# Reordering of layer 0's early projection units, eviction sequence and engine issue windows around the start of the mixer

A Trainium2 kernel in Tile, reviewed for correctness before it was run.

## The reference

~~~python
import jax, jax.numpy as jnp
from jax import lax
import numpy as np
D_MODEL = 1024
BATCH = 1
SEQ = 256
DEPTH = 2
CHUNK = 64
Q_BLOCK = 128
MLA_HEADS = 8
Q_LORA = 384
KV_LORA = 256
QK_NOPE = 64
QK_ROPE = 32
V_HEAD = 64
ROPE_THETA = 10000.0
MLSTM_HEADS = 8
MLSTM_HEAD_DIM = 64
MLSTM_W = MLSTM_HEADS * MLSTM_HEAD_DIM
MLSTM_CONV = 4
D_FF = 2816
FFN_CONV = 3
MLA_W = MLA_HEADS * V_HEAD
IN_SIZES = (Q_LORA, KV_LORA, QK_ROPE,
            MLSTM_W, MLSTM_W, MLSTM_W, MLSTM_W,
            MLSTM_HEADS, MLSTM_HEADS,
            D_MODEL, D_MODEL)
IN_COLS = sum(IN_SIZES)
kernel_name = "hybrid_mla_mlstm_convffn_adaln"
def _rmsnorm(x, w, eps=1e-6):
    x32 = x.astype(jnp.float32)
    y = x32 * lax.rsqrt(jnp.mean(x32 * x32, axis=-1, keepdims=True) + eps)
    return y.astype(x.dtype) * w
def _rope(x, positions):
    half = x.shape[-1] // 2
    inv = ROPE_THETA ** (-jnp.arange(half, dtype=jnp.float32) / half)
    ang = positions.astype(jnp.float32)[..., None] * inv
    if x.ndim == 4:
        ang = ang[:, :, None, :]
    cos = jnp.cos(ang).astype(x.dtype)
    sin = jnp.sin(ang).astype(x.dtype)
    x1, x2 = x[..., :half], x[..., half:]
    return jnp.concatenate([x1 * cos - x2 * sin, x2 * cos + x1 * sin], axis=-1)
def _causal_dwconv(x, w, b):
    k_w, ch = w.shape
    y = lax.conv_general_dilated(
        x, w[:, None, :].astype(x.dtype), window_strides=(1,),
        padding=[(k_w - 1, 0)], dimension_numbers=("NWC", "WIO", "NWC"),
        feature_group_count=ch)
    return y + b
def _mla_attention(q_nope, q_rope, k_nope, k_rope, v):
    s_len = q_nope.shape[1]
    scale = (QK_NOPE + QK_ROPE) ** -0.5
    outs = []
    for qb in range(s_len // Q_BLOCK):
        s0, e = qb * Q_BLOCK, (qb + 1) * Q_BLOCK
        sc = (jnp.einsum("bqhd,bkhd->bhqk", q_nope[:, s0:e], k_nope[:, :e])
              + jnp.einsum("bqhr,bkr->bhqk", q_rope[:, s0:e], k_rope[:, :e]))
        sc = sc.astype(jnp.float32) * scale
        q_chunk = (s0 + jnp.arange(Q_BLOCK)) // CHUNK
        k_chunk = jnp.arange(e) // CHUNK
        sc = jnp.where(k_chunk[None, :] <= q_chunk[:, None], sc, -jnp.inf)
        p = jax.nn.softmax(sc, axis=-1).astype(v.dtype)
        outs.append(jnp.einsum("bhqk,bkhd->bqhd", p, v[:, :e]))
    return jnp.concatenate(outs, axis=1)
def _mlstm_chunkwise(q, k, v, i_pre, log_f):
    bsz, s_len, nh, dk = q.shape
    dv = v.shape[-1]
    L = CHUNK
    nc = s_len // L
    f32 = jnp.float32
    def to_chunks(a):
        return jnp.moveaxis(a.astype(f32).reshape((bsz, nc, L) + a.shape[2:]), 1, 0)
    xs = tuple(to_chunks(a) for a in (q, k, v, i_pre, log_f))
    causal = jnp.tril(jnp.ones((L, L), dtype=bool))
    def step(carry, inp):
        C, n, m = carry
        qc, kc, vc, ic, fc = inp
        b = jnp.cumsum(fc, axis=1).transpose(0, 2, 1)
        ih = ic.transpose(0, 2, 1)
        log_d = jnp.where(causal, b[..., :, None] - b[..., None, :] + ih[..., None, :], -jnp.inf)
        log_inter = b + m[..., None]
        m_t = jnp.maximum(log_inter, jnp.max(log_d, axis=-1))
        w_intra = jnp.exp(log_d - m_t[..., None])
        w_inter = jnp.exp(log_inter - m_t)
        s = jnp.einsum("bthd,bshd->bhts", qc, kc) * w_intra
        num = (jnp.einsum("bhts,bshv->bhtv", s, vc)
               + w_inter[..., None] * jnp.einsum("bhvk,bthk->bhtv", C, qc))
        den = s.sum(-1) + w_inter * jnp.einsum("bhk,bthk->bht", n, qc)
        h = num / jnp.maximum(jnp.abs(den), jnp.exp(-m_t))[..., None]
        b_last = b[..., -1]
        log_w = b_last[..., None] - b + ih
        m_new = jnp.maximum(b_last + m, jnp.max(log_w, axis=-1))
        w_s = jnp.exp(log_w - m_new[..., None])
        decay = jnp.exp(b_last + m - m_new)
        C = decay[..., None, None] * C + jnp.einsum("bhs,bshv,bshk->bhvk", w_s, vc, kc)
        n = decay[..., None] * n + jnp.einsum("bhs,bshk->bhk", w_s, kc)
        return (C, n, m_new), h.transpose(0, 2, 1, 3)
    init = (jnp.zeros((bsz, nh, dv, dk), f32), jnp.zeros((bsz, nh, dk), f32),
            jnp.zeros((bsz, nh), f32))
    _, hs = lax.scan(step, init, xs)
    return jnp.moveaxis(hs, 0, 1).reshape(bsz, s_len, nh, dv).astype(v.dtype)
def _mixer(h, positions, w_in, q_norm_w, kv_norm_w, w_uq, w_ukv, conv_w, conv_b,
           gate_b, head_norm_w, w_br_mla, w_br_mlstm, w_out):
    bsz, s_len, _ = h.shape
    split_at = [int(s) for s in np.cumsum(IN_SIZES)[:-1]]
    proj = h @ w_in
    c_q, c_kv, k_rope, q_m, k_m, v_m, o_m, i_m, f_m, g_mla, g_mlstm = jnp.split(proj, split_at, axis=-1)
    q = (_rmsnorm(c_q, q_norm_w) @ w_uq).reshape(bsz, s_len, MLA_HEADS, QK_NOPE + QK_ROPE)
    q_nope, q_rope = q[..., :QK_NOPE], _rope(q[..., QK_NOPE:], positions)
    kv = (_rmsnorm(c_kv, kv_norm_w) @ w_ukv).reshape(bsz, s_len, MLA_HEADS, QK_NOPE + V_HEAD)
    k_nope, v = kv[..., :QK_NOPE], kv[..., QK_NOPE:]
    k_rope = _rope(k_rope, positions)
    y_mla = _mla_attention(q_nope, q_rope, k_nope, k_rope, v).reshape(bsz, s_len, MLA_W)
    qk = jax.nn.silu(_causal_dwconv(jnp.concatenate([q_m, k_m], axis=-1), conv_w, conv_b))
    q_m, k_m = jnp.split(qk, 2, axis=-1)
    i_pre, f_pre = jnp.split(jnp.concatenate([i_m, f_m], axis=-1) + gate_b, 2, axis=-1)
    hd = (bsz, s_len, MLSTM_HEADS, MLSTM_HEAD_DIM)
    hm = _mlstm_chunkwise(q_m.reshape(hd), k_m.reshape(hd) * (MLSTM_HEAD_DIM ** -0.5),
                          v_m.reshape(hd), i_pre.astype(jnp.float32),
                          jax.nn.log_sigmoid(f_pre.astype(jnp.float32)))
    hm = _rmsnorm(hm, head_norm_w.reshape(MLSTM_HEADS, MLSTM_HEAD_DIM))
    y_mlstm = jax.nn.sigmoid(o_m) * hm.reshape(bsz, s_len, MLSTM_W)
    merged = (jax.nn.sigmoid(g_mla) * (y_mla @ w_br_mla)
              + jax.nn.sigmoid(g_mlstm) * (y_mlstm @ w_br_mlstm))
    return merged @ w_out
def _conv_ffn(h, w_up, conv_w, conv_b, w_down):
    u = _causal_dwconv(h @ w_up, conv_w, conv_b)
    a, val = jnp.split(u, 2, axis=-1)
    return (jax.nn.gelu(a) * val) @ w_down
def setup_inputs(seed: int = 0) -> dict:
    key = jax.random.key(seed)
    ks = jax.random.split(key, 32)
    f32 = jnp.float32
    def nrm(k, shape, scale):
        return jax.random.normal(k, shape, f32) * scale
    def gain(k, shape):
        return 1.0 + 0.02 * jax.random.normal(k, shape, f32)
    offsets = jax.random.randint(ks[2], (BATCH, 1), 0, 4096, dtype=jnp.int32)
    positions = offsets + jnp.arange(SEQ, dtype=jnp.int32)[None, :]
    gate_b = jnp.concatenate([
        0.1 * jax.random.normal(ks[12], (DEPTH, MLSTM_HEADS), f32),
        3.0 + 3.0 * jax.random.uniform(ks[13], (DEPTH, MLSTM_HEADS), f32)], axis=-1)
    return {
        "x": nrm(ks[0], (BATCH, SEQ, D_MODEL), 1.0),
        "c": nrm(ks[1], (BATCH, D_MODEL), 1.0),
        "positions": positions,
        "ada_w": nrm(ks[3], (DEPTH, D_MODEL, 6 * D_MODEL), 0.5 * D_MODEL ** -0.5),
        "ada_b": nrm(ks[4], (DEPTH, 6 * D_MODEL), 0.02),
        "norm_mix_w": gain(ks[5], (DEPTH, D_MODEL)),
        "w_in": nrm(ks[6], (DEPTH, D_MODEL, IN_COLS), D_MODEL ** -0.5),
        "q_norm_w": gain(ks[7], (DEPTH, Q_LORA)),
        "kv_norm_w": gain(ks[8], (DEPTH, KV_LORA)),
        "w_uq": nrm(ks[9], (DEPTH, Q_LORA, MLA_HEADS * (QK_NOPE + QK_ROPE)), Q_LORA ** -0.5),
        "w_ukv": nrm(ks[10], (DEPTH, KV_LORA, MLA_HEADS * (QK_NOPE + V_HEAD)), KV_LORA ** -0.5),
        "mlstm_conv_w": nrm(ks[11], (DEPTH, MLSTM_CONV, 2 * MLSTM_W), MLSTM_CONV ** -0.5),
        "mlstm_conv_b": nrm(ks[14], (DEPTH, 2 * MLSTM_W), 0.02),
        "mlstm_gate_b": gate_b,
        "mlstm_head_norm_w": gain(ks[15], (DEPTH, MLSTM_W)),
        "w_br_mla": nrm(ks[16], (DEPTH, MLA_W, D_MODEL), MLA_W ** -0.5),
        "w_br_mlstm": nrm(ks[17], (DEPTH, MLSTM_W, D_MODEL), MLSTM_W ** -0.5),
        "w_out": nrm(ks[18], (DEPTH, D_MODEL, D_MODEL), D_MODEL ** -0.5),
        "norm_ffn_w": gain(ks[19], (DEPTH, D_MODEL)),
        "ffn_w_up": nrm(ks[20], (DEPTH, D_MODEL, 2 * D_FF), D_MODEL ** -0.5),
        "ffn_conv_w": nrm(ks[21], (DEPTH, FFN_CONV, 2 * D_FF), FFN_CONV ** -0.5),
        "ffn_conv_b": nrm(ks[22], (DEPTH, 2 * D_FF), 0.02),
        "ffn_w_down": nrm(ks[23], (DEPTH, D_FF, D_MODEL), D_FF ** -0.5),
        "final_norm_w": gain(ks[24], (D_MODEL,)),
    }
def reference(x, c, positions, ada_w, ada_b, norm_mix_w, w_in, q_norm_w, kv_norm_w,
              w_uq, w_ukv, mlstm_conv_w, mlstm_conv_b, mlstm_gate_b, mlstm_head_norm_w,
              w_br_mla, w_br_mlstm, w_out, norm_ffn_w, ffn_w_up, ffn_conv_w, ffn_conv_b,
              ffn_w_down, final_norm_w):
    c_act = jax.nn.silu(c)
    for l in range(DEPTH):
        mod = (c_act @ ada_w[l] + ada_b[l])[:, None, :]
        sh1, sc1, g1, sh2, sc2, g2 = jnp.split(mod, 6, axis=-1)
        h = _rmsnorm(x, norm_mix_w[l]) * (1 + sc1) + sh1
        x = x + g1 * _mixer(h, positions, w_in[l], q_norm_w[l], kv_norm_w[l], w_uq[l], w_ukv[l],
                            mlstm_conv_w[l], mlstm_conv_b[l], mlstm_gate_b[l],
                            mlstm_head_norm_w[l], w_br_mla[l], w_br_mlstm[l], w_out[l])
        h = _rmsnorm(x, norm_ffn_w[l]) * (1 + sc2) + sh2
        x = x + g2 * _conv_ffn(h, ffn_w_up[l], ffn_conv_w[l], ffn_conv_b[l], ffn_w_down[l])
    return _rmsnorm(x, final_norm_w)
_drawn_inputs = setup_inputs
def setup_inputs(seed=0):
    import zlib
    import numpy as np
    out = dict(_drawn_inputs(seed))
    spreads = {}
    factors = {'norm_mix_w': 8.0,
     'q_norm_w': 8.0,
     'kv_norm_w': 8.0,
     'mlstm_conv_b': 64.0,
     'mlstm_head_norm_w': 8.0,
     'norm_ffn_w': 6.136,
     'ffn_conv_b': 6.438,
     'final_norm_w': 8.469}
    for name, (base, spread) in spreads.items():
        noise = np.random.default_rng([zlib.crc32(name.encode()), seed]).standard_normal(out[name].shape)
        drawn = base * np.exp(spread * noise) if base else spread * noise
        out[name] = __import__('jax').numpy.asarray(drawn.astype(out[name].dtype))
    for name, factor in factors.items():
        out[name] = (out[name] * factor).astype(out[name].dtype)
    return out
~~~

## The kernel before

This version passed the check below.

Parts that the change does not touch are left out, as marked.

~~~python
import math
from contextlib import ExitStack
import numpy as np
import concourse.bacc as bacc
import concourse.bass as bass
import concourse.tile as tile
from concourse import mybir
from concourse.bass_utils import run_bass_kernel_spmd
F32 = mybir.dt.float32
F32R = mybir.dt.float32r
I32 = mybir.dt.int32
AF = mybir.ActivationFunctionType
ALU = mybir.AluOpType
AX = mybir.AxisListType
PSUM = bass.MemoryType.PSUM
P = 128
T = 256
D = 1024
KB = D // P
DEPTH = 2
NH = 8
DFF = 2816
FB = DFF // P
EPS = 1e-6
BIG = float(2.0 ** 100)
_OFF = {}
_n = 0
for _k, _w in (("nm", 8), ("adab", 48), ("nf", 8), ("qn", 3), ("kvn", 2), ("cw", 32), ("cb", 8), ("hn", 4),
               ("fcw", 132), ("fcb", 44), ("gb", 1), ("fin", 8)):
    _OFF[_k] = _n
    _n += _w
NPP = _n
NPP_FIRST = 24
TWO_PI = 2.0 * math.pi
def _top_bits(v, bits):
    return math.floor(v * 2.0 ** bits) / 2.0 ** bits
C_HI = math.fmod(2.0 ** 16 / TWO_PI, 1.0)
# ... lines 38 to 40 left out
C_MID = math.fmod(2.0 ** 4 / TWO_PI, 1.0)
D1 = _top_bits(C_MID, 11)
D2 = C_MID - D1
PI_A = 6.28125
PI_B = TWO_PI - PI_A
BRANCH_PUMPS = (0, 2, 4, 6)
OUT_PUMPS = ((1, 2, 3, 4, 5), ())
UP_PUMPS = ((4, 6, 8), ())
DOWN_PUMPS = ((2, 2, 2, 2, 2, 1, 1, 1, 1, 1, 1), (1,) * 8)
NORM_AT = 11
EARLY_FILLERS = ((2,), (3,), (), ())
PLAIN_HEADS = (1, 3)
FIRST = (0, 1, 2, 9, 10, 3)
NATIVE = 2
DELAYS = dict(kr=6, c=1, gates=3)
MLA_DELAY = (3, 2)
MASK_SLOTS = (4, 3) + (2,) * 6
LATER = (2, 2, 2, 1)
STEP = 4
class _Part:
    def __init__(self, nk, m):
        self.nk, self.m, self.cut, self.tiles = nk, m, (nk + 1) // 2, []
    def cols(self, i):
        return (self.cut if i == 0 else self.nk - self.cut) * self.m
    def at(self, k, sl):
        i = int(k >= self.cut)
        o = (k - i * self.cut) * self.m
        return self.tiles[i][:, o + sl.start:o + sl.stop]
class _Weights:
    def __init__(self, nc, act, dve, raw, hi, lo, nm, ahead):
        self.act, self.dve = act, dve
        self.nc, self.raw, self.hi, self.lo, self.nm, self.ahead = nc, raw, hi, lo, nm, ahead
        self.list, self.raws, self.parts = [], {}, {}
        self.loaded = self.at = self.n = 0
        self.pieces = []
    def add(self, src, nk, m):
        self.list.append((src, nk, m))
    def load(self, src):
        t = self.raw.tile([P, 1024], F32, name=self.nm("raw"), tag="raw")[:, :src.shape[-1]]
        self.nc.sync.dma_start(t, src)
        return t
    def split(self, r):
        o = STEP * (self.n % 8)
        self.n += 1
        h = self.hi.tile([P, 1024 + 8 * STEP], F32R, name=self.nm("whi"), tag="whi")[:, o:o + r.shape[-1]]
        l = self.lo.tile([P, 1024 + 8 * STEP], F32R, name=self.nm("wlo"), tag="wlo")[:, o:o + r.shape[-1]]
# ... lines 87 to 89 left out
    def load_to(self, n):
        while self.loaded < min(n, len(self.list)):
            src, nk, m = self.list[self.loaded]
            part = _Part(nk, m)
            c0 = 0
            for i in range(2):
                c = part.cols(i)
                part.tiles.append(self.load(src[:, c0:c0 + c]))
                c0 += c
            self.raws[self.loaded] = part
            self.loaded += 1
    def queue_split(self, n):
        if n >= len(self.list) or n in self.parts:
            return
        self.load_to(n + 1)
        src, nk, m = self.list[n]
        raw = self.raws.pop(n)
        hi, lo = _Part(nk, m), _Part(nk, m)
        def piece(i):
            def emit():
                h, l = self.split(raw.tiles[i])
                hi.tiles.append(h)
                lo.tiles.append(l)
            return emit
        self.pieces += [piece(0), piece(1)]
        self.parts[n] = (hi, lo)
    def emit_piece(self):
        if self.pieces:
            self.pieces.pop(0)()
    def flush(self):
        while self.pieces:
            self.emit_piece()
    def take(self):
        n = self.at
        self.queue_split(n)
# ... lines 125 to 129 left out
class _Engine:
    def __init__(self, tc, eng, window):
        self.tc, self.eng, self.window, self.done = tc, eng, window, []
    def __getattr__(self, name):
# ... lines 134 to 143 left out
def hybrid_trunk(ctx, tc, a):
# ... lines 145 to 147 left out
    def pool(name, bufs, space=None):
        if space is None:
            return ctx.enter_context(tc.tile_pool(name=name, bufs=bufs))
        return ctx.enter_context(tc.tile_pool(name=name, bufs=bufs, space=space))
# ... lines 152 to 165 left out
    def bank():
        return psum.tile([P, 512], F32, name=nm("bank"), tag="bank", bufs=8)
    def w256(dt=F32, tag="w256", bufs=8):
        return work.tile([P, T], dt, name=nm(tag), tag=tag, bufs=bufs)
    def w384(tag="w384", bufs=6):
        return work.tile([P, 384], F32, name=nm(tag), tag=tag, bufs=bufs)
    def w512(tag="w512", bufs=4):
        return work.tile([P, 520], F32, name=nm(tag), tag=tag, bufs=bufs)
    def small(n, dt=F32, bufs=12):
        return work.tile([P, n], dt, name=nm("sm"), tag=f"sm{n}", bufs=bufs)
    def u_tile(tag):
        return upool.tile([P, KB, T + 2], F32R, name=nm(tag), tag=tag)
    def v2(t):
        return t.rearrange("p (n t) -> p n t", n=2)
    W = _Weights(nc, act, dve, wraw, whi, wlo, nm, ahead=2)
    sides = []
    background, done = [], set()
    def spawn(g):
        sides.append(g)
    def delayed(n, g):
        for _ in range(n):
            yield
        yield from g
    def advance():
        for g in list(sides):
            try:
                next(g)
            except StopIteration:
                sides.remove(g)
    def drain():
        while sides:
            advance()
    def unit(slots, evict=None, ada=()):
        for i, s in enumerate(slots):
            advance()
            W.emit_piece()
            if i in ada:
                pump()
            s()
        if evict is not None:
            spawn(evict)
    def fm_steps(out, w, h, ks, msl, h0=0, start=True, stop=True):
        wh, wl = w
        hh, hl = h
        for i, k in enumerate(ks):
            first = start and i == 0
            last = stop and i == len(ks) - 1
            pe.matmul(out, wh.at(k, msl), hh[:, h0 + k, :], start=first, stop=False)
            pe.matmul(out, wh.at(k, msl), hl[:, h0 + k, :], start=False, stop=False)
            pe.matmul(out, wl.at(k, msl), hh[:, h0 + k, :], start=False, stop=last)
    def tm_steps(out, w, h, ks, tb, csl, start=True, stop=True):
        wh, wl = w
        hh, hl = h
        tsl = slice(tb * P, tb * P + P)
        for i, k in enumerate(ks):
            first = start and i == 0
            last = stop and i == len(ks) - 1
            pe.matmul(out, hh[:, k, tsl], wh.at(k, csl), start=first, stop=False)
            pe.matmul(out, hl[:, k, tsl], wh.at(k, csl), start=False, stop=False)
            pe.matmul(out, hh[:, k, tsl], wl.at(k, csl), start=False, stop=last)
    def pair_slots(w, h, outs=None, split=False):
        if outs:
            def slot(ks):
                def run():
                    for k in ks:
                        for j in range(2):
                            fm_steps(outs[j], w, h, [k], slice(j * P, (j + 1) * P),
                                     start=k == 0, stop=k == KB - 1)
                return run
            return [slot(range(2 * i, 2 * i + 2)) for i in range(4)], outs
        if split:
            outs = [bank()[:, :T], bank()[:, :T]]
        else:
            b = bank()
            outs = [b[:, :T], b[:, T:2 * T]]
        def slot(j, k0):
            def run():
                fm_steps(outs[j], w, h, range(k0, k0 + 4), slice(j * P, (j + 1) * P),
                         start=k0 == 0, stop=k0 == 4)
            return run
        return [slot(j, k0) for j in range(2) for k0 in (0, 4)], outs
    mod = [const.tile([P, 48], F32, name=f"mod{l}") for l in range(DEPTH)]
    pp = const.tile([P, DEPTH, NPP], F32, name="pp")
    x = const.tile([P, KB, T], F32, name="x")
    sact = const.tile([P, D], F32, name="sact")
    def ppc(l, key, i, p0=0, p1=P):
        o = _OFF[key] + i
        return pp[p0:p1, l, o:o + 1]
    def ada_block(l, ci, tiles):
        raw = tiles.tile([P, D], F32, name=nm("ada"), tag="ada")
        nc.sync.dma_start(raw, a["ada"][l, ci])
# ... lines 257 to 259 left out
    def pump():
        if not background:
            return
        l, ci = background.pop(0)
        ada_block(l, ci, wada)
        s, n_ = ci // 8, 1 if ci // 8 == 5 else 8
        if n_ == 1 or ci % 8 == 7:
            cols = mod[l][:, ci + 1 - n_:ci + 1]
            o = _OFF["adab"] + ci + 1 - n_
            dve.tensor_tensor(cols, cols, pp[:, l, o:o + n_], ALU.add)
            done.add((l, s) if n_ == 8 else (l, s, ci % 8))
            if s == 2:
                dve.tensor_scalar(cols, cols, 0.5, None, ALU.mult)
    setup_stack = ExitStack()
    setup = setup_stack.enter_context(tc.tile_pool(name="setup", bufs=1))
    trig = const.tile([P, T], F32, name="trig")
    trigq = const.tile([P, T], F32, name="trigq")
    csts = const.tile([P, 2], F32, name="csts")
    warm = const.tile([P, 1], F32, name="warm")
    dve.memset(warm, 0.0)
    ones = const.tile([P, P], F32, name="ones")
    dve.memset(ones, 1.0)
    ccol = setup.tile([P, KB], F32, name="ccol")
    nc.sync.dma_start(ccol, a["ccol"])
    cst = const.tile([P, 2 * P], F32, name="cst")
    nc.scalar.dma_start(cst[:, :P], a["cst"][:, :P])
    act.activation(warm, warm, AF.Tanh)
    pos = setup.tile([P, 32], I32, name="pos")
    sign = csts[:, 1:2]
    angle = w256(tag="kr", bufs=1)
    nc.sync.dma_start(x[:, 0:4, :], a["x"][:, 0:4, :])
    nc.sync.dma_start(x[:, 4:8, :], a["x"][:, 4:8, :])
# ... lines 292 to 296 left out
    shares = const.tile([P, 2], F32, name="shares")
    for i, n in enumerate((384, 256)):
        dve.memset(shares[:, i:i + 1], 1.0 / n)
    minus_half = const.tile([P, 1], F32, name="minus_half")
    dve.memset(minus_half, -0.5)
    halfpi = const.tile([P, 1], F32, name="halfpi")
    dve.memset(halfpi, math.pi / 2)
    qscale = 96.0 ** -0.5
    def rotary_angles():
        M0 = 1.5 * 2.0 ** 23
        n = 32
        def wt():
            return setup.tile([P, n], F32, name=nm("rot"))
        def times(out, v, c):
            gp.tensor_scalar(out, v, c, None, ALU.mult)
        def cut_at(out, v, m):
            gp.tensor_scalar(out, v, m, -m, ALU.add, ALU.add)
        def add_times(v, c, w):
            times(t, v, c)
            gp.tensor_tensor(w, w, t, ALU.add)
        def turns(src, c, first=False):
            times(t, src, c)
            cut_at(q, t, M0)
            if first:
                gp.tensor_tensor(f, t, q, ALU.subtract)
            else:
                gp.tensor_tensor(t, t, q, ALU.subtract)
                gp.tensor_tensor(f, f, t, ALU.add)
        f, ang, big, low, t, q = [wt() for _ in range(6)]
        times(ang, pos, csts[:, 0:1])
        cut_at(big, ang, M0 * 2.0 ** 16)
        gp.tensor_tensor(low, ang, big, ALU.subtract)
        mid = ang
        cut_at(mid, low, M0 * 2.0 ** 4)
        gp.tensor_tensor(low, low, mid, ALU.subtract)
        turns(big, C1 * 2.0 ** -16, True)
        turns(big, C2 * 2.0 ** -16)
        add_times(big, C3 * 2.0 ** -16, f)
        turns(mid, D1 * 2.0 ** -4)
        add_times(mid, D2 * 2.0 ** -4, f)
        cut_at(q, f, M0)
        gp.tensor_tensor(f, f, q, ALU.subtract)
        add_times(f, TWO_PI, low)
        f = low
# ... lines 341 to 343 left out
        add_times(q, -PI_B, f)
        for i in range(4):
            nc.gpsimd.dma_start(angle[64 + 16 * i:80 + 16 * i, :].rearrange("p (c t) -> p c t", c=8), f)
    def rotary_finish():
        f = angle[64:128]
        arg = w256()
        lim = 3.1415925
        dve.tensor_scalar(f, f, lim, -lim, ALU.min, ALU.max)
        dve.scalar_tensor_tensor(arg[64:96], f[0:32], -1.0, f[0:32], ALU.mult, ALU.min)
        dve.tensor_scalar(arg[96:128], f[32:64], sign[96:128], None, ALU.mult)
        act.activation(trig[64:96], arg[64:96], AF.Sin, bias=halfpi[64:96])
        act.activation(trig[96:128], arg[96:128], AF.Sin)
        act.activation(trigq[64:128], trig[64:128], AF.Copy, scale=qscale)
    def rsqrt_cols(v, n):
        y = small(n)
        gp.tensor_tensor(y, v, minus_half[:, 0:1].to_broadcast([P, n]), ALU.pow)
        return y
    def bcast_mm(y, n):
        bc = bank()
        for j in range(n):
            pe.matmul(bc[:, j * P:(j + 1) * P], y[:, j:j + 1].to_broadcast([P, P]), ident,
                      start=True, stop=True)
        return bc
    def square_sum(n, b, eng):
        sq = w256(tag="sq", bufs=2)
        act.activation(sq, x[:, b, :], AF.Square)
        n.left -= 1
        if n.left == KB - 1:
            n.sum = work.tile([P, T], F32, name=nm("sqs"), tag="sqs", bufs=1)
            n.first = sq
        elif n.left:
            eng.tensor_tensor(n.sum, n.first, sq, ALU.add)
            n.first = n.sum
        return sq
    def square_mm(n, sq):
        for v in (n.sum, sq):
            for tb in range(2):
                pe.matmul(n.stat[:, tb:tb + 1], v[:, tb * P:tb * P + P], ones[:, 0:1],
                          start=v is n.sum and tb == 0, stop=v is sq and tb == 1)
        n.ready = True
    class _Norm:
        pass
    def norm_start():
        n = _Norm()
        n.stat, n.left, n.ready, n.filled = bank(), KB, False, set()
        n.l = n.rs = n.h = n.u = None
        return n
# ... lines 391 to 393 left out
    def norm_columns(n, l, wkey, sh, sc):
# ... lines 395 to 397 left out
        n.am = const.tile([P, 8], F32, name=nm("am"), tag="am", bufs=2)
# ... lines 399 to 405 left out
    def u_fill(n, b):
        if n.u is not None:
            if n.l is None:
                act.activation(n.u[:, b, :T], x[:, b, :], AF.Copy, scale=n.am[:, b:b + 1])
                return
            uh, ul = n.u
            act.activation(uh[:, b, :T], x[:, b, :], AF.Copy, scale=n.am[:, b:b + 1])
            dve.scalar_tensor_tensor(ul[:, b, :T], x[:, b, :], n.am[:, b:b + 1], uh[:, b, :T].bitcast(F32),
                                     ALU.mult, ALU.subtract)
    def x_evict(b, src, gate, n):
        dve.scalar_tensor_tensor(x[:, b, :], src, gate, x[:, b, :], ALU.mult, ALU.add)
        yield
# ... lines 418 to 430 left out
    def rs_tile(y, last=False):
# ... lines 432 to 434 left out
        rs = work.tile([P, T], F32, name=nm("rs"), tag="rs", bufs=1)
        act.copy(rs, bc[:, :T])
        return rs
    def norm_rest(n):
# ... lines 439 to 446 left out
        hh = hpool.tile([P, KB, T + STEP], F32R, name=nm("hh"), tag="hh")[:, :, :T]
        hl = hpool.tile([P, KB, T + STEP], F32R, name=nm("hl"), tag="hl")[:, :, :T]
        for k0 in range(0, KB, 2):
# ... lines 450 to 459 left out
            yield
        n.h = hh, hl
    def norm_h(n):
        while n.h is None:
            advance()
        return n.h
    def u_banks():
        return [bank()[:, :T + 2] for _ in range(2)]
    def u_evict(n, outs, then):
        while n.rs is None:
            yield
        ts = []
        for o in outs:
            shc = small(1)
            act.copy(shc, o[:, T:T + 1])
            t = w256()
            dve.tensor_tensor(t, o[:, :T], n.rs, ALU.mult)
            ts.append((t, shc))
        for t, shc in ts:
            act.activation(t, t, AF.Identity, bias=shc)
        yield from then([t for t, _ in ts])
    def mixer(l, n, begun):
        def sub(name):
            st = ExitStack()
            return st, st.enter_context(tc.tile_pool(name=f"{name}{l}", bufs=1, reuse_waits="tile"))
        def mt(shape, name, dt=F32):
            return mx.tile(shape, dt, name=nm(name), tag=name)
        mx_stack, mx = sub("mx")
        II = mt([P, 2, 16], "II")
        LF = mt([P, 2, 16], "LF")
        CS = mt([P, 2, 16], "CS")
        AA = mt([P, 2, 16], "AA")
# ... lines 492 to 504 left out
        gt = sA.tile([40, T], F32, name=nm("gt"), tag="gt")
        ats = sA.tile([8, T], F32, name=nm("ats"), tag="ats")
        M = sA.tile([8, T], F32, name=nm("M"), tag="M")
        cc_ = sA.tile([P, 5, T], F32, name=nm("cqkv"), tag="cqkv")
        maxima = dram.tile([1, NH * T], F32, name=nm("maxima"), tag="maxima")
        scanned = []
        cbank = bank()
        later = LATER if begun else (0,) * 4
        ch, cl = [], []
        def c_evict(i0, srcs):
            sqs = []
            for i, src in enumerate(srcs):
                sq = w256()
                act.activation(sq, src, AF.Square)
                b = i0 + i
                act.activation(cc_[:, b, :], src, AF.Copy, scale=ppc(l, "qn", b) if b < 3 else ppc(l, "kvn", b - 3))
                sqs.append(sq)
            yield
            for i, sq in enumerate(sqs):
                for tb in range(2):
                    b = i0 + i
                    g = b // 3
                    pe.matmul(cbank[:, 2 * g + tb:2 * g + tb + 1], sq[:, tb * P:(tb + 1) * P], shares[:, g:g + 1],
                              start=b + tb == 0, stop=b + tb == 5)
        def misc_evict(misc):
            act.activation(gt, misc[0:40], AF.Identity, bias=ppc(l, "gb", 0, 0, 40))
            r1 = w256()
            r2 = w256()
            dve.tensor_tensor(r1[64:96], misc[64:96], trig[64:96], ALU.mult)
            dve.tensor_tensor(r2[64:96], misc[96:128], trig[96:128], ALU.mult)
            kr = w256(tag="kr", bufs=1)
            dve.tensor_tensor(kr[64:96], r1[64:96], r2[64:96], ALU.add)
            o_ = _OFF["hn"]
            dve.tensor_scalar(hnh, pp[:, l, o_:o_ + 4], 0.5, None, ALU.mult)
            for _ in range(DELAYS["kr"]):
                yield
            for p0 in (64, 96):
                nc.gpsimd.dma_start(kall[p0:p0 + 32], kr[64:96].unsqueeze(1).to_broadcast([32, NH, T]))
        def c_norms():
            v = small(4)
            dve.tensor_scalar(v, cbank[:, 0:4], EPS, None, ALU.add)
            y = rsqrt_cols(v, 4)
            for _ in range(2 + later[3]):
                yield
            bc = bcast_mm(y, 4)
            yield
            ch.append(u_tile("ua")[:, 0:5, :T])
            cl.append(u_tile("ub")[:, 0:5, :T])
            parts = ((0, 2), (2, 3), (3, 5))
            for p0, p1 in parts:
                bsl = bc[:, 0:T] if p0 < 3 else bc[:, T:2 * T]
                t = cc_[:, p0:p1, :]
                dve.tensor_tensor(t, t, bsl.unsqueeze(1).to_broadcast([P, p1 - p0, T]), ALU.mult)
                act.copy(ch[0][:, p0:p1, :], t)
            yield
            for p0, p1 in parts:
                dve.tensor_tensor(cl[0][:, p0:p1, :], cc_[:, p0:p1, :], ch[0][:, p0:p1, :].bitcast(F32), ALU.subtract)
        def gates():
            b1 = bank()
# ... lines 564 to 568 left out
            def g8():
                return work.tile([P, 2, 8], F32, name=nm("g8"), tag="g8", bufs=10)
            ab = g8()
            dve.scalar_tensor_tensor(ab, fT, -1.0, fT, ALU.mult, ALU.max)
            e = g8()
            act.activation(e, ab, AF.Exp, scale=-1.0)
            yield
            r = g8()
# ... lines 577 to 591 left out
            mg = 1.5 * 2.0 ** 15
            for src, dst in ((lf, LF), (iT, II)):
                dve.tensor_scalar(dst[:, :, 0:8], src, mg, -mg, ALU.add, ALU.add)
                dve.tensor_tensor(dst[:, :, 8:16], src, dst[:, :, 0:8], ALU.subtract)
# ... lines 596 to 625 left out
            act.activation(floor, m, AF.Exp, scale=-1.0)
        def conv_silu(blk0, srcs):
            zs = []
            for j, src in enumerate(srcs):
# ... lines 630 to 647 left out
            for j in range(2):
                b = blk0 + j
                dst = (qm + km)[b // 2][:, b % 2, :]
                dve.scalar_tensor_tensor(dst, ths[j], 1.0, zs[j], ALU.add, ALU.mult)
        def uq_evict(h0, b):
            bv = v2(b)
            act.activation(qall[0:64, h0:h0 + 2, :], bv[0:64], AF.Copy, scale=qscale)
# ... lines 655 to 665 left out
        def vm_slots(w, b):
            def slot(tb, k0):
                def run():
                    tm_steps(b[:, tb * T:(tb + 1) * T], w, h, range(k0, k0 + 4), tb, slice(0, 256),
# ... lines 670 to 672 left out
        def run_filler(i, ada=()):
            w = W.take()
            b = bank()
            if i < 2:
                unit(vm_slots(w, b), vm_evict(i, b), ada)
                return
            def slot(j, k0):
                def run():
                    fm_steps(b[:, j * T:(j + 1) * T], w, h, range(k0, k0 + 4), slice(j * P, (j + 1) * P),
# ... lines 682 to 740 left out
        def mlstm_head(hd, nb, spair):
            E = s2.tile([P, 2, P], F32, name=nm("E"), tag="E", bufs=2)
# ... lines 743 to 751 left out
            S = spair[hd % 2][0]
# ... lines 753 to 756 left out
            act.activation(dd[:, P:T], tgl[:, hd, P:T], AF.Exp, scale=-1.0, bias=AA[:, 0, hd:hd + 1])
            act.activation(dd[:, T:384], E[:, 1, :], AF.Exp, scale=-1.0, bias=AA[:, 1, hd:hd + 1])
            yield
            pw = w384()
            dve.scalar_tensor_tensor(pw, S[:, :384], 1.0 / 32.0, dd, ALU.mult, ALU.mult)
            yield
            cs = slice(hd % 4 * 65, hd % 4 * 65 + 65)
            pe.matmul(nb[0][:, cs], pw[:, 0:P], vaug[:, 0, hd, :], start=True, stop=True)
            pe.matmul(nb[1][:, cs], pw[:, P:T], vaug[:, 0, hd, :], start=True, stop=False)
            pe.matmul(nb[1][:, cs], pw[:, T:384], vaug[:, 1, hd, :], start=False, stop=True)
            if hd % 4 == 3:
                yield
                yield from mlstm_out(hd // 4, nb)
        def mlstm_out(i, nb):
# ... lines 771 to 803 left out
            dve.scalar_tensor_tensor(v2(yy), tho[:, 2 * i:2 * i + 2, :], 1.0, v2(tr), ALU.add, ALU.mult)
            yield
            ylh, yll = mt([P, 2, T], f"qm{i}", F32R), mt([P, 2, T], f"km{i}", F32R)
            yl.append((ylh, yll))
            for b in range(2):
                act.activation(ylh[:, b, :], yy[:, b * T:(b + 1) * T], AF.Copy,
                               scale=hnh[:, 2 * i + b:2 * i + b + 1])
            yield
            for b in range(2):
                dve.scalar_tensor_tensor(yll[:, b, :], yy[:, b * T:(b + 1) * T],
                                         hnh[:, 2 * i + b:2 * i + b + 1],
                                         ylh[:, b, :].bitcast(F32), ALU.mult, ALU.subtract)
        if begun:
            h, first = begun
            for i in range(2):
                spawn(c_evict(2 * i, first[i][:2]))
            spawn(c_evict(4, first[2][:1]))
            spawn(misc_evict(first[2][1]))
            advance()
        else:
            first = {}
            spawn(norm_rest(n))
            for i in range(2):
                slots, outs = pair_slots(W.take(), n.u, u_banks())
                unit(slots, u_evict(n, outs, lambda ts, i=i: c_evict(2 * i, ts)))
            h = norm_h(n)
            slots, outs = pair_slots(W.take(), h, [bank()[:, :T], bank()[:, :T]])
            unit(slots, c_evict(4, outs[:1]))
            spawn(misc_evict(outs[1]))
        for i in range(4):
            if 3 + i in first:
                spawn(conv_silu(2 * i, first[3 + i][:2]))
            else:
                slots, outs = pair_slots(W.take(), h)
                unit(slots, conv_silu(2 * i, outs))
            if i == 0:
                spawn(delayed(DELAYS["c"] if begun else 0, c_norms()))
                spawn(delayed(DELAYS["gates"] if begun else 0, gates()))
            for j in EARLY_FILLERS[i]:
                if 7 + j in first:
                    spawn(gate_evict(j - 2, first[7 + j][2]))
                else:
                    run_filler(j)
        for c in range(2):
            w = W.take()
            for hp in range(2):
                b = bank()
                def slot(j, b=b, w=w, hp=hp):
                    def run():
                        fm_steps(b[:, j * T:(j + 1) * T], w, (ch[0], cl[0]), range(3),
                                 slice((2 * hp + j) * P, (2 * hp + j + 1) * P))
                    return run
                unit([slot(0), slot(1)], uq_evict(4 * c + 2 * hp, b))
        w = W.take()
        for hp in range(2):
            b = bank()
            def slot(b=b, hp=hp):
                for j in range(2):
                    fm_steps(b[:, j * T:(j + 1) * T], w, (ch[0], cl[0]), range(2),
                             slice((2 * hp + j) * P, (2 * hp + j + 1) * P), h0=3)
            unit([slot], uk_evict(hp, b))
        ckv = (ch[0][:, 3:5, :], cl[0][:, 3:5, :])
# ... lines 866 to 875 left out
        tgl = s2.tile([P, 8, T], F32, name=nm("tgl"), tag="tgl")
        tg += [tga, tgl]
        def spread():
            while not scanned:
                yield
            for h0, h1 in ((0, 2), (2, NH)):
                with tc.issue_after(act.done[-1]):
                    nc.scalar.dma_start(tgl[:, h0:h1, :].rearrange("p h t -> p (h t)"),
                                        maxima[:, h0 * T:h1 * T].to_broadcast([P, (h1 - h0) * T]))
        g = spread()
        while next(g, g) is not g:
            advance()
        left = list(late_fillers)
        def fill():
# ... lines 890 to 908 left out
        mh = hpool.tile([P, KB, T + STEP], F32R, name=nm("mh"), tag="hh")[:, :, :T]
        ml = hpool.tile([P, KB, T + STEP], F32R, name=nm("ml"), tag="hl")[:, :, :T]
# ... lines 911 to 957 left out
    def ffn(l, fx, n):
        gh = fx.tile([P, FB, T + STEP], F32R, name=nm("gh"), tag="gh")[:, :, :T]
        gl = fx.tile([P, FB, T + STEP], F32R, name=nm("gl"), tag="gl")[:, :, :T]
        def evict(j, srcs):
            zs = []
            for s, src in enumerate(srcs):
# ... lines 964 to 996 left out
        for i, (m, s) in enumerate(down_order()):
# ... lines 998 to 1000 left out
            if s == 0:
                banks[m] = bank()[:, :T]
            def slot(ks, out=banks[m], w=w, s=s):
                def run():
                    fm_steps(out, w, (gh, gl), ks, slice(0, P), h0=hb * s,
# ... lines 1006 to 1014 left out
    def down_order():
        order = []
        for mp in range(KB // 2):
            p, q = 2 * mp, 2 * mp + 1
            order += [(p, 0), (q, 0), (p, 1), (q, 1)] if mp < 3 else [(p, 0), (p, 1), (q, 0), (q, 1)]
        return order
    late_fillers = [i for i in range(12) if all(i not in e for e in EARLY_FILLERS)]
    for l in range(DEPTH):
        units = list(range(3))
        for c in range(4):
            units += [3 + c] + [7 + i for i in EARLY_FILLERS[c]]
        for i in units:
            if l or i not in FIRST:
                W.add(a["w_in"][l, i], KB, 256)
        for c in range(2):
# ... lines 1030 to 1042 left out
    NU = len(FIRST)
    pe.window = act.window = dve.window = gp.window = 0
    act_c = const.tile([P, KB], F32, name="act_c")
    act.activation(act_c, ccol, AF.Tanh, scale=0.5)
    dve.scalar_tensor_tensor(act_c, act_c, 1.0, ccol, ALU.add, ALU.mult)
    dve.tensor_scalar(act_c, act_c, 0.5, None, ALU.mult)
    bcs = []
    for i in range(2):
        bc = bank()
        for j in range(4):
            pe.matmul(bc[:, j * P:(j + 1) * P], act_c[:, 4 * i + j:4 * i + j + 1].to_broadcast([P, P]), ident,
                      start=True, stop=True)
        bcs.append(bc)
    ada0 = setup_stack.enter_context(tc.tile_pool(name="ada0", bufs=5))
    hh = hpool.tile([P, KB, T + STEP], F32R, name=nm("hh"), tag="hh")[:, :, :T]
    hl = hpool.tile([P, KB, T + STEP], F32R, name=nm("hl"), tag="hl")[:, :, :T]
    h32 = u_tile("ua").bitcast(F32)[:, :, :T]
    xr = u_tile("ub").bitcast(F32)[:, :, :T]
    m0 = mod[0]
    ob, on = _OFF["adab"], _OFF["nm"]
    plus = const.tile([P, KB], F32, name="plus")
    sq = xr
    for i in range(0, KB, 4):
        act.activation(sq[:, i:i + 2, :], x[:, i:i + 2, :], AF.Square)
        dve.tensor_tensor(sq[:, i + 2:i + 4, :], x[:, i + 2:i + 4, :], x[:, i + 2:i + 4, :], ALU.mult)
        dve.tensor_tensor(sq[:, i:i + 2, :], sq[:, i:i + 2, :], sq[:, i + 2:i + 4, :], ALU.add)
        act.copy(sact[:, 128 * i:128 * i + 512], bcs[i // 4])
    dve.tensor_tensor(sq[:, 0:2, :], sq[:, 0:2, :], sq[:, 4:6, :], ALU.add)
    act.activation(warm, warm, AF.Sin)
    stat = bank()
    for i in range(2):
        for tb in range(2):
            pe.matmul(stat[:, tb:tb + 1], sq[:, i, tb * P:tb * P + P], ones[:, 0:1],
                      start=i + tb == 0, stop=i + tb == 2)
    dve.scalar_tensor_tensor(plus, pp[:, 0, ob + 8:ob + 16], 1.0, pp[:, 0, on:on + 8], ALU.add, ALU.mult)
    def ada_columns(k):
        ada_block(0, 8 + k, ada0)
        ada_block(0, k, ada0)
    def normalised(b):
        n_ = b.stop - b.start
        dve.tensor_tensor(xr[:, b, :], x[:, b, :], rs.unsqueeze(1).to_broadcast([P, n_, T]), ALU.mult)
# ... lines 1084 to 1087 left out
    rs = rs_tile(y)
    begun = {}
    for i in FIRST:
        b = bank()
        begun[i] = b[:, :T], b[:, T:2 * T], v2(b)
    normalised(slice(0, 1))
    for k in range(KB):
# ... lines 1095 to 1101 left out
        col = m0[:, 8 + k:9 + k]
        act.activation(col, col, AF.Identity, scale=pp[:, 0, on + k:on + k + 1], bias=plus[:, k:k + 1])
        col = m0[:, k:k + 1]
        act.activation(col, col, AF.Identity, bias=pp[:, 0, ob + k:ob + k + 1])
        for dst in (h32, hh):
            act.activation(dst[:, k, :], xr[:, k, :], AF.Identity, bias=m0[:, k:k + 1], scale=m0[:, 8 + k:9 + k])
        if k == 0:
            normalised(slice(1, 2))
        elif k < 4:
            normalised(slice(2 * k, 2 * k + 2))
        dve.tensor_tensor(hl[:, k, :], h32[:, k, :], hh[:, k, :].bitcast(F32), ALU.subtract)
        parts = {}
        for i, r in enumerate(raws):
            c0 = max(NATIVE * 256 - 1024 * i, 0)
            if c0 < r.shape[-1]:
                parts[i] = c0, W.split(r[:, c0:])
        if k == KB - 1:
            rotary_finish()
            act.activation(warm, warm, AF.Tanh)
        for u, ui in enumerate(FIRST):
            for j in range(2):
                c = u * 256 + j * P
                i, c = c // 1024, c % 1024
                first, last = k + j == 0, k + j == KB
                out = begun[ui][j]
                if u < NATIVE:
                    pe.matmul(out, raws[i][:, c:c + P], h32[:, k, :], start=first, stop=last)
                else:
                    c0, (wh, wl) = parts[i]
                    wh, wl = wh[:, c - c0:c - c0 + P], wl[:, c - c0:c - c0 + P]
                    pe.matmul(out, wh, hh[:, k, :], start=first, stop=False)
                    pe.matmul(out, wh, hl[:, k, :], start=False, stop=False)
                    pe.matmul(out, wl, hh[:, k, :], start=False, stop=last)
    W.queue_split(W.at)
    W.flush()
    pe.window, act.window, dve.window, gp.window = 1000, 8, 8, 2
    beyond = const.tile([P, P], F32, name="beyond")
    def late_constants():
        for _ in range(8):
            yield
        with tc.issue_after(act.done[-1]):
            nc.scalar.dma_start(beyond, a["mask"])
    setup_stack.close()
    spawn(late_constants())
    n = None
    for l in range(DEPTH):
        background.extend((l, 8 * s + i) for s in (2, 4, 3, 5) for i in range(8))
        if l + 1 < DEPTH:
            background.extend((l + 1, 8 * s + i) for s in (1, 0) for i in range(8))
        n = mixer(l, n, ((hh, hl), begun) if l == 0 else None)
        with tc.tile_pool(name=f"fx{l}", bufs=1, reuse_waits="tile") as fx:
            n = ffn(l, fx, n)
    spawn(norm_rest(n))
    drain()
    for k in range(0, KB, 2):
# ... lines 1157 to 1163 left out
def _pack(w, cols):
    K, M = w.shape
# ... lines 1166 to 1181 left out
def _w_in_columns():
    off = np.cumsum((0, 384, 256, 32, 512, 512, 512, 512, 8, 8, 1024, 1024))
    cq, ckv, kr, q, k, v, o, im, fm, ga, gl = [np.arange(off[j], off[j + 1]) for j in range(11)]
    pad = np.full(24, -1)
    misc = np.concatenate([im, pad, fm, pad, kr, kr[16:], kr[:16]])
    return np.concatenate([cq, ckv, misc, q, k, v, o, ga, gl])
def _w_uq_columns():
    cols = []
# ... lines 1190 to 1198 left out
def _layout(i):
# ... lines 1200 to 1202 left out
    out["pos"] = np.tile(i["positions"].astype(np.int32).reshape(8, 32), (16, 1))
# ... lines 1204 to 1245 left out
def kernel(**inputs):
# ... lines 1247 to 1249 left out
    for k, v in arrays.items():
        aps[k[3:]] = nc.dram_tensor(k, v.shape, mybir.dt.from_np(v.dtype), kind="ExternalInput").ap()
    aps["out"] = nc.dram_tensor("out_0", (P, KB, T), F32, kind="ExternalOutput").ap()
# ... lines 1253 to 1258 left out
~~~

## The change

The change shortens the hand-over from the fused adaLN and projection prologue into layer 0's mixer. The conv and misc units move to the front of `FIRST`, so the conv, rotary and gate chains can start first, and the evictions are stepped by hand in a chosen order. ACT and DVE stay in strict order until `widen` opens their windows. Some work moves from ACT to DVE, activation-table warm-ups are rearranged, and the low-part matmuls of one unit are issued last so that they need not wait for the weight split.

~~~diff
--- before.py
+++ after.py
@@ -49,14 +49,14 @@
 DOWN_PUMPS = ((2, 2, 2, 2, 2, 1, 1, 1, 1, 1, 1), (1,) * 8)
 NORM_AT = 11
 EARLY_FILLERS = ((2,), (3,), (), ())
 PLAIN_HEADS = (1, 3)
-FIRST = (0, 1, 2, 9, 10, 3)
+FIRST = (3, 2, 0, 1, 9, 10)
 NATIVE = 2
-DELAYS = dict(kr=6, c=1, gates=3)
+DELAYS = dict(kr=6, shares=2, c=3, gates=1)
 MLA_DELAY = (3, 2)
 MASK_SLOTS = (4, 3) + (2,) * 6
-LATER = (2, 2, 2, 1)
+LATER = (2, 2, 2, 0)
 STEP = 4
 class _Part:
     def __init__(self, nk, m):
         self.nk, self.m, self.cut, self.tiles = nk, m, (nk + 1) // 2, []
@@ -203,17 +203,21 @@
                 pump()
             s()
         if evict is not None:
             spawn(evict)
-    def fm_steps(out, w, h, ks, msl, h0=0, start=True, stop=True):
+    def fm_steps(out, w, h, ks, msl, h0=0, start=True, stop=True, late_lo=False):
         wh, wl = w
         hh, hl = h
         for i, k in enumerate(ks):
             first = start and i == 0
             last = stop and i == len(ks) - 1
             pe.matmul(out, wh.at(k, msl), hh[:, h0 + k, :], start=first, stop=False)
             pe.matmul(out, wh.at(k, msl), hl[:, h0 + k, :], start=False, stop=False)
-            pe.matmul(out, wl.at(k, msl), hh[:, h0 + k, :], start=False, stop=last)
+            if not late_lo:
+                pe.matmul(out, wl.at(k, msl), hh[:, h0 + k, :], start=False, stop=last)
+        for i, k in enumerate(ks):
+            if late_lo:
+                pe.matmul(out, wl.at(k, msl), hh[:, h0 + k, :], start=False, stop=stop and i == len(ks) - 1)
     def tm_steps(out, w, h, ks, tb, csl, start=True, stop=True):
         wh, wl = w
         hh, hl = h
         tsl = slice(tb * P, tb * P + P)
@@ -222,9 +226,9 @@
             last = stop and i == len(ks) - 1
             pe.matmul(out, hh[:, k, tsl], wh.at(k, csl), start=first, stop=False)
             pe.matmul(out, hl[:, k, tsl], wh.at(k, csl), start=False, stop=False)
             pe.matmul(out, hh[:, k, tsl], wl.at(k, csl), start=False, stop=last)
-    def pair_slots(w, h, outs=None, split=False):
+    def pair_slots(w, h, outs=None, split=False, late_lo=False):
         if outs:
             def slot(ks):
                 def run():
                     for k in ks:
@@ -240,9 +244,9 @@
             outs = [b[:, :T], b[:, T:2 * T]]
         def slot(j, k0):
             def run():
                 fm_steps(outs[j], w, h, range(k0, k0 + 4), slice(j * P, (j + 1) * P),
-                         start=k0 == 0, stop=k0 == 4)
+                         start=k0 == 0, stop=k0 == 4, late_lo=late_lo)
             return run
         return [slot(j, k0) for j in range(2) for k0 in (0, 4)], outs
     mod = [const.tile([P, 48], F32, name=f"mod{l}") for l in range(DEPTH)]
     pp = const.tile([P, DEPTH, NPP], F32, name="pp")
@@ -352,9 +356,8 @@
         dve.scalar_tensor_tensor(arg[64:96], f[0:32], -1.0, f[0:32], ALU.mult, ALU.min)
         dve.tensor_scalar(arg[96:128], f[32:64], sign[96:128], None, ALU.mult)
         act.activation(trig[64:96], arg[64:96], AF.Sin, bias=halfpi[64:96])
         act.activation(trig[96:128], arg[96:128], AF.Sin)
-        act.activation(trigq[64:128], trig[64:128], AF.Copy, scale=qscale)
     def rsqrt_cols(v, n):
         y = small(n)
         gp.tensor_tensor(y, v, minus_half[:, 0:1].to_broadcast([P, n]), ALU.pow)
         return y
@@ -515,24 +518,33 @@
             sqs = []
             for i, src in enumerate(srcs):
                 sq = w256()
                 act.activation(sq, src, AF.Square)
+                sqs.append(sq)
+            for i, src in enumerate(srcs):
                 b = i0 + i
-                act.activation(cc_[:, b, :], src, AF.Copy, scale=ppc(l, "qn", b) if b < 3 else ppc(l, "kvn", b - 3))
-                sqs.append(sq)
-            yield
+                gain = ppc(l, "qn", b) if b < 3 else ppc(l, "kvn", b - 3)
+                if begun:
+                    dve.tensor_scalar(cc_[:, b, :], src, gain, None, ALU.mult)
+                else:
+                    act.activation(cc_[:, b, :], src, AF.Copy, scale=gain)
+            for _ in range(1 + (DELAYS["shares"] if begun else 0)):
+                yield
             for i, sq in enumerate(sqs):
                 for tb in range(2):
                     b = i0 + i
                     g = b // 3
                     pe.matmul(cbank[:, 2 * g + tb:2 * g + tb + 1], sq[:, tb * P:(tb + 1) * P], shares[:, g:g + 1],
                               start=b + tb == 0, stop=b + tb == 5)
         def misc_evict(misc):
             act.activation(gt, misc[0:40], AF.Identity, bias=ppc(l, "gb", 0, 0, 40))
+            if begun:
+                yield
             r1 = w256()
             r2 = w256()
             dve.tensor_tensor(r1[64:96], misc[64:96], trig[64:96], ALU.mult)
             dve.tensor_tensor(r2[64:96], misc[96:128], trig[96:128], ALU.mult)
+            yield
             kr = w256(tag="kr", bufs=1)
             dve.tensor_tensor(kr[64:96], r1[64:96], r2[64:96], ALU.add)
             o_ = _OFF["hn"]
             dve.tensor_scalar(hnh, pp[:, l, o_:o_ + 4], 0.5, None, ALU.mult)
@@ -812,15 +824,27 @@
             for b in range(2):
                 dve.scalar_tensor_tensor(yll[:, b, :], yy[:, b * T:(b + 1) * T],
                                          hnh[:, 2 * i + b:2 * i + b + 1],
                                          ylh[:, b, :].bitcast(F32), ALU.mult, ALU.subtract)
+        def widen():
+            yield
+            yield
+            act.window = dve.window = 8
+            act.activation(warm, warm, AF.Exp)
         if begun:
             h, first = begun
-            for i in range(2):
-                spawn(c_evict(2 * i, first[i][:2]))
-            spawn(c_evict(4, first[2][:1]))
-            spawn(misc_evict(first[2][1]))
-            advance()
+            conv, misc = conv_silu(0, first[3][:2]), misc_evict(first[2][1])
+            cs = [c_evict(i0, src) for i0, src in ((4, first[2][:1]), (0, first[0][:2]), (2, first[1][:2]))]
+            W.queue_split(W.at)
+            next(conv)
+            next(conv)
+            next(misc)
+            W.flush()
+            next(misc)
+            for c in cs:
+                next(c)
+            act.activation(trigq[64:128], trig[64:128], AF.Copy, scale=qscale)
+            sides.extend([conv, misc] + cs + [widen()])
         else:
             first = {}
             spawn(norm_rest(n))
             for i in range(2):
@@ -830,12 +854,10 @@
             slots, outs = pair_slots(W.take(), h, [bank()[:, :T], bank()[:, :T]])
             unit(slots, c_evict(4, outs[:1]))
             spawn(misc_evict(outs[1]))
         for i in range(4):
-            if 3 + i in first:
-                spawn(conv_silu(2 * i, first[3 + i][:2]))
-            else:
-                slots, outs = pair_slots(W.take(), h)
+            if 3 + i not in first:
+                slots, outs = pair_slots(W.take(), h, late_lo=bool(first) and i == 1)
                 unit(slots, conv_silu(2 * i, outs))
             if i == 0:
                 spawn(delayed(DELAYS["c"] if begun else 0, c_norms()))
                 spawn(delayed(DELAYS["gates"] if begun else 0, gates()))
@@ -1067,9 +1089,9 @@
         dve.tensor_tensor(sq[:, i + 2:i + 4, :], x[:, i + 2:i + 4, :], x[:, i + 2:i + 4, :], ALU.mult)
         dve.tensor_tensor(sq[:, i:i + 2, :], sq[:, i:i + 2, :], sq[:, i + 2:i + 4, :], ALU.add)
         act.copy(sact[:, 128 * i:128 * i + 512], bcs[i // 4])
     dve.tensor_tensor(sq[:, 0:2, :], sq[:, 0:2, :], sq[:, 4:6, :], ALU.add)
-    act.activation(warm, warm, AF.Sin)
+    act.activation(warm, warm, AF.Silu)
     stat = bank()
     for i in range(2):
         for tb in range(2):
             pe.matmul(stat[:, tb:tb + 1], sq[:, i, tb * P:tb * P + P], ones[:, 0:1],
@@ -1116,9 +1138,8 @@
             if c0 < r.shape[-1]:
                 parts[i] = c0, W.split(r[:, c0:])
         if k == KB - 1:
             rotary_finish()
-            act.activation(warm, warm, AF.Tanh)
         for u, ui in enumerate(FIRST):
             for j in range(2):
                 c = u * 256 + j * P
                 i, c = c // 1024, c % 1024
@@ -1131,11 +1152,9 @@
                     wh, wl = wh[:, c - c0:c - c0 + P], wl[:, c - c0:c - c0 + P]
                     pe.matmul(out, wh, hh[:, k, :], start=first, stop=False)
                     pe.matmul(out, wh, hl[:, k, :], start=False, stop=False)
                     pe.matmul(out, wl, hh[:, k, :], start=False, stop=last)
-    W.queue_split(W.at)
-    W.flush()
-    pe.window, act.window, dve.window, gp.window = 1000, 8, 8, 2
+    pe.window, gp.window = 1000, 2
     beyond = const.tile([P, P], F32, name="beyond")
     def late_constants():
         for _ in range(8):
             yield
~~~

## The check

The check is the build for the chip, then a run in the instruction-level simulator with its race detector on. The run must end, and the outputs must be finite and agree with the reference within bounds. The ways it can end:

A. it passes
B. a data race: two accesses to the same memory (SBUF, PSUM or DRAM) that nothing orders, a PSUM bank conflict among them
C. a semaphore race: a wait that different increments can meet, or an increment or clear that is not ordered with a wait and can change what the wait sees
D. deadlock or hang: instructions wait on each other for ever, whether the build finds the cycle, the simulator stops, or the run times out
E. NaN or inf turns up in an output or on the way
F. wrong values: finite, but they differ from the reference by more than the check allows
G. a read of memory that was never written or still holds another tile's data, or an access out of bounds
H. the build refuses the kernel: no space, an operand or instruction that the hardware rules do not allow, or a check of the builder such as low-precision accumulation
I. the chip stops the program with an error

## The review, before the run

**Statistics bank `cbank` (least trust).** The five `c_evict` blocks share one PSUM bank. Columns 0–1 hold the q mean square (b = 0, 1, 2). Columns 2–3 hold the kv mean square (b = 3, 4), since the slice is `2 * g + tb` with `g = b // 3`. The flags are unchanged: `start=b + tb == 0, stop=b + tb == 5`. They are right only if b = 0 is issued first and b = 4 last, which the old spawn order 0, 2, 4 gave.

The new list is `((4, first[2][:1]), (0, first[0][:2]), (2, first[1][:2]))`. Each generator gets one `next`, and all three then enter `sides` in that order. Each passes `1 + DELAYS["shares"]` = 3 yields, one of them in the manual `next`. All three therefore emit their matmuls in the third `advance()`, with b = 4 first. The squares are also produced in that order, and all matmuls write the same bank, so no reordering rescues it. The PE sequence is:

- b = 4, tb = 0 and 1: columns 2 and 3, no start, with stop on the second.
- b = 0, tb = 0: start. As the Trainium skill's PSUM page states, this clears the written bits of the whole 2 KiB bank in the quadrants written, here all four.
- b = 0, tb = 1, then b = 1 and b = 2: the q columns overwrite once, then accumulate correctly.
- b = 3: columns 2 and 3 have clear bits, so the matmul overwrites and the b = 4 contribution is lost.

The kv statistic becomes the sum over 128 channels times 1/256, about half the true mean square. `rsqrt_cols` then returns about √2 times the right factor. Layer 0's normalised `c_kv` is about 41% too large, so `k_nope` and `v` are too. Scores and values both shift, far beyond rounding. Everything stays finite.

The b = 4 matmul also opens a fresh tile without start. If the slot's columns 2–3 keep set bits from a `begun` bank, it adds to another tile's bytes. The simulator may refuse that as a stale read; otherwise b = 3 overwrites it anyway.

**Reader order.** `c_norms` is delayed by 3, so it reads `cbank` in the fourth advance, after the matmuls. The order is safe.

**`w256`, 8 slots.** `z` has its own tag and conv makes `th` only after its two hand steps, so the hand-stepped part wants 2 (`r1`, `r2`) + 5 (`sq`) = 7. All five squares find a slot. The two `th` tiles of the first `advance()` bring the count to 9, and the `kr` add on DVE frees the two slots of `r1` and `r2`. It needs no later ACT instruction, because it reads only `r1` and `r2`, which DVE writes before the five `cc_` writes. No cycle found.

**PSUM slots.** There are still six `begun` banks, `cbank` and the gates and unit banks. The evictions release the `begun` banks before the eight run out.

**`FIRST`.** It holds the same set, so the `W.add` list is unchanged. `begun` is keyed by unit number. The packed column order depends on host code not shown, which presumably uses `FIRST`.

**`late_lo`.** Start stays on the first high matmul. Stop moves to the last low matmul. Same products, safe.

**Rotary.** `trigq` is now written before `uq_evict` reads it. `trig` is in the const pool, so closing `setup` does not matter. `kr` reuses `angle`'s single slot after its readers. Safe.

**Generators.** `misc_evict` has the two yields that its two `next` calls need. `conv_silu` needs two as well; its body is partly hidden, but its final stage suggests them.

**Layer 1.** It still evicts c in the order 0, 2, 4, so its statistics are right.

**Windows and warm-ups.** Strict ACT and DVE order only adds ordering. `Silu` and `Exp` on `warm` are finite, and no arithmetic uses the result.

Chances: A 5%, B 1%, C 1%, D 5%, E 2%, F 69%, G 12%, H 4%, I 1%.
Forecast: F.

## The result

The version read memory that it had not written, or went out of bounds.

~~~text
RuntimeError: Attempt to read data for psum tensor bank_112_664 (id: 11) accessed memory that's potentially conflicting with
  - bank_21_211 (line 167, 
~~~

## The repair

A later version passed the same check. Against the failing version:

~~~diff
--- before.py
+++ after.py
@@ -837,19 +837,19 @@
             W.queue_split(W.at)
             next(conv)
             next(conv)
             next(misc)
             W.flush()
             next(misc)
             for c in cs:
                 next(c)
             act.activation(trigq[64:128], trig[64:128], AF.Copy, scale=qscale)
-            sides.extend([conv, misc] + cs + [widen()])
+            sides.extend([conv, misc] + cs[1:] + cs[:1] + [widen()])
         else:
             first = {}
             spawn(norm_rest(n))
             for i in range(2):
                 slots, outs = pair_slots(W.take(), n.u, u_banks())
                 unit(slots, u_evict(n, outs, lambda ts, i=i: c_evict(2 * i, ts)))
             h = norm_h(n)
             slots, outs = pair_slots(W.take(), h, [bank()[:, :T], bank()[:, :T]])
             unit(slots, c_evict(4, outs[:1]))
~~~

## Why

**The fault.** It is the order in which the three `c_evict` generators enter `sides`. All of them write one PSUM tile, `cbank`, with flags tied to block numbers rather than to issue order: `start=b + tb == 0, stop=b + tb == 5`. Only block b = 0 carries start, so b = 0 must be issued first.

The failing version builds `cs` with the b = 4 generator in front and queues it that way: `sides.extend([conv, misc] + cs + [widen()])`.

**The count.** With `begun` set, each generator yields `1 + DELAYS["shares"]` = 3 times before its matmuls. The loop `for c in cs:` with `next(c)` takes each to its first yield. The first two `advance()` calls take it to the second and third. The third `advance()` issues the matmuls of all three generators, in list order. The first matmuls into `cbank` are therefore those of b = 4, tb = 0 and 1, into columns 2 and 3, without start.

**How the message arises.** A tile gets its slot at its first write, here b = 4's matmul. The bank tag has `bufs=8`. At least nine bank tiles were written earlier: two in `bcs`, `stat`, and six in `begun`. A slot that held another tile is therefore to be expected for `cbank`, and the message names such a tile. A matmul without start may add to what is in PSUM, which reads it. `cbank` had not yet written those bytes itself, and the simulator refused the read: "Attempt to read data for psum tensor bank_112_664 (id: 11) accessed memory that's potentially conflicting with". The older tile is listed as `bank_21_211 (line 167`. By the printed line markers, line 167 is the `psum.tile` call inside `bank()`.

**The repair.** Its one changed line, `sides.extend([conv, misc] + cs[1:] + cs[:1] + [widen()])`, queues the generators as b = 0–1, b = 2–3, b = 4. In the third `advance()` b = 0 now comes first with start and clears the bank's written bits. Blocks 1 and 2 then add to columns 0–1. Block 3 overwrites columns 2–3, and block 4 adds to them with stop. Both the stale read and the arithmetic are put right, so this is a cure.

The manual loop still runs b = 4 first. It issues only squares and gains there, which set no PSUM flags. `FIRST`, `late_lo`, the windows, the warm-ups and the moved `trigq` line are all unchanged in the passing version, so none of them is enough to cause this failure.

**Had the read been let through (not run).** On a chip, the start of b = 0 would have cleared the written bits of the whole bank. Block 3 would then have overwritten b = 4's share. The kv mean square would have lost 128 of its 256 channels.

**Not settled.** The message is cut off and prints only generated names. That `bank_112_664` is `cbank` follows from the code and the one-line repair, not from the text. Which earlier tile `bank_21_211` is remains open. So does whether the simulator objected because written bits of columns 2–3 were set or only because the bytes belonged to another tile.

## On a chip

A chip would not refuse the read, but it would give wrong numbers without an error. By the Trainium skill's PSUM page, b = 0's start clears the written bits of the whole bank on the quadrants written, so b = 3 would overwrite b = 4's sum and the kv statistic would cover half its channels. The stale bytes themselves would be lost in that overwrite; none of this was run on a chip.

## The review in hindsight

The review named the cause, the reordered `c_evict` generators and the missing start, but it forecast F with 69% and gave G only 12%. The step that was given too little weight is: "If the slot's columns 2–3 keep set bits from a `begun` bank, it adds to another tile's bytes. The simulator may refuse that as a stale read; otherwise b = 3 overwrites it anyway."

It left the slot's history as an "if" and weighed the damage to the final values instead. The question was which failure comes first. The accumulation onto a foreign slot is the first matmul of the group, long before any output is compared.

The code shows that `cbank` is unlikely to have a fresh slot. Two `bcs`, one `stat` and six `begun` tiles are written before it, nine tiles on `bufs=8`. Each `begun` bank also leaves all 512 columns written, because only its `k + j == 0` matmul starts. That count should have moved weight from F to G, although which older tile owned the slot could not be read off.

The rest of the trace stands: three yields, the third `advance()`, and the loss of b = 4 that would follow on a chip.

## What to carry to other kernels

When a change reorders generators or units that share one PSUM accumulation bank, list the matmuls in their new issue order and check that the one with start is really first. Flags computed from a block number stay tied to the old order. If a matmul without start comes first, count the tiles that used the tag earlier: on a reused slot the simulator can refuse the read before any wrong value appears.
